# A change to a kernel

A Trainium2 kernel in raw Bass. Each change is traced through the code before it is run; then its result is given, and at the end why.

## The inputs

From the reference program:

~~~python
D_MODEL = 1024
BATCH = 1
SEQ = 256
DEPTH = 2
N_MIXERS = 2
N_CONV_LAYERS = (DEPTH + 1) // 2
N_ATTN_LAYERS = DEPTH // 2
D_FF = 2816
CONV_WIDTH = 31
DIFF_HEAD_DIM = 64
N_DIFF_HEADS = D_MODEL // (2 * DIFF_HEAD_DIM)
Q_BLOCK = 128
EPS = 1e-6
kernel_name = "hybrid_conformer_conv_diff_attn_macaron"
_drawn_inputs = setup_inputs
def setup_inputs(seed: int = 0) -> dict:
    key = jax.random.key(seed)
    ks = jax.random.split(key, 24)
    D, F, W, H, d = D_MODEL, D_FF, CONV_WIDTH, N_DIFF_HEADS, DIFF_HEAD_DIM
    NC, NA = N_CONV_LAYERS, N_ATTN_LAYERS
    nrm = lambda k, shape, s: jax.random.normal(k, shape, jnp.float32) * s
    gain = lambda k, shape: 1.0 + nrm(k, shape, 0.02)
    return {
        "x": nrm(ks[0], (BATCH, SEQ, D), 1.0),
        "ffn_norm": gain(ks[1], (DEPTH, 2, D)),
        "ffn_w_in": nrm(ks[2], (DEPTH, 2, D, 2 * F), D ** -0.5),
        "ffn_w_out": nrm(ks[3], (DEPTH, 2, F, D), F ** -0.5),
        "mix_norm": gain(ks[4], (DEPTH, D)),
        "conv_w_in": nrm(ks[5], (NC, D, 2 * D), D ** -0.5),
        "conv_b_in": nrm(ks[6], (NC, 2 * D), 0.02),
        "conv_dw": nrm(ks[7], (NC, W, D), W ** -0.5),
        "conv_dw_b": nrm(ks[8], (NC, D), 0.02),
        "conv_ln_g": gain(ks[9], (NC, D)),
        "conv_ln_b": nrm(ks[10], (NC, D), 0.02),
        "conv_w_out": nrm(ks[11], (NC, D, D), D ** -0.5),
        "conv_b_out": nrm(ks[12], (NC, D), 0.02),
        "attn_w_qkv": nrm(ks[13], (NA, D, 3 * D), D ** -0.5),
        "attn_q_norm": gain(ks[14], (NA, d)),
        "attn_k_norm": gain(ks[15], (NA, d)),
        "attn_lq1": nrm(ks[16], (NA, d), 0.1),
        "attn_lk1": nrm(ks[17], (NA, d), 0.1),
        "attn_lq2": nrm(ks[18], (NA, d), 0.1),
        "attn_lk2": nrm(ks[19], (NA, d), 0.1),
        "attn_subln_g": gain(ks[20], (NA, 2 * d)),
        "attn_w_out": nrm(ks[21], (NA, D, D), D ** -0.5),
    }
def setup_inputs(seed=0):
    import zlib
    import numpy as np
    out = dict(_drawn_inputs(seed))
    spreads = {}
    factors = {'ffn_norm': 3.373,
     'mix_norm': 2.917,
     'conv_b_in': 3.73,
     'conv_ln_g': 3.484,
     'conv_ln_b': 3.742,
     'attn_q_norm': 7.459,
     'attn_k_norm': 7.827,
     'attn_subln_g': 6.488}
    for name, (base, spread) in spreads.items():
        noise = np.random.default_rng([zlib.crc32(name.encode()), seed]).standard_normal(out[name].shape)
        drawn = base * np.exp(spread * noise) if base else spread * noise
        out[name] = __import__('jax').numpy.asarray(drawn.astype(out[name].dtype))
    for name, factor in factors.items():
        out[name] = (out[name] * factor).astype(out[name].dtype)
    return out
~~~

## The kernel

This version passes the check below. Parts that the changes do not touch are left out, as marked.

~~~python
import math
from contextlib import ExitStack
import numpy as np
import concourse.bass as bass
from concourse import mybir
ALU = mybir.AluOpType
ACT = mybir.ActivationFunctionType
F32 = mybir.dt.float32
F32R = mybir.dt.float32r
AX_X = mybir.AxisListType.X
P = 128
D = 1024
T = 256
TT = T // P
# ... lines 15 to 18 left out
H = 8
DH = 64
# ... lines 21 to 27 left out
BANK = 512
# ... lines 29 to 72 left out
PAIR = 2
GROUP = 4
TURNOVER = 14
SC_SLOTS = 3
AT_SLOTS = 8
# ... lines 78 to 81 left out
def trunk(nc, x, ffn_norm, mix_norm, conv_b_in, conv_b_out,
          attn_q_norm, attn_k_norm, attn_lq1, attn_lk1, attn_lq2, attn_lk2, attn_subln_g,
          shape_first, shape_dist, conv_table, conv_diags, units, out):
    with ExitStack() as ctx:
        def sb(name, shape, dt=F32):
            return ctx.enter_context(nc.sbuf_tensor(name, shape, dt))
        def sem(name):
            return ctx.enter_context(nc.semaphore(name))
        raw = [sb(f"raw{i}", [P, UNIT]) for i in range(RAW)]
        w_hi = [sb(f"w_hi{i}", [P, UNIT], F32R) for i in range(RING)]
        w_lo = [sb(f"w_lo{i}", [P, UNIT], F32R) for i in range(RING)]
        xs = sb("xs", [P, TT, D])
        xg = sb("xg", [P, TT, D])
        gain = sb("gain", [P, 2, D])
        a_hi = sb("a_hi", [P, KT, T], F32R)
        a_lo = sb("a_lo", [P, KT, T], F32R)
        h_hi = sb("h_hi", [P, 2, 2, T], F32R)
        h_lo = sb("h_lo", [P, 2, 2, T], F32R)
        hs = sb("hs", [P, 2, TT, CH])
        hid, sil = hs[:, 0, :, :], hs[:, 1, :, :]
        first = sb("first", [P, P + KT])
        ident = first[:, 0:P]
        gain0 = first[:, P:P + KT]
        dist = sb("dist", [P, 2 * P])[:, :]
        ss = sb("ss", [P, 6, TT, 2])
        rstd = sb("rstd", [P, 6, TT])
        msq = sb("msq", [P, 6, TT])
        exponent = sb("exponent", [P, 8])
        diags = sb("diags", [P, DIAG_RING, HALF_COLS])
        mix = sb("mix", [P, MIX])
        junk = mix[:, 0:2 * BANK].rearrange("p (t n) -> p t n", t=TT)
        acc = ctx.enter_context(nc.psum_tensor("acc", [P, 4, BANK], F32))
        pg = ctx.enter_context(nc.psum_tensor("pg", [P, 2, BANK], F32))
        pt = ctx.enter_context(nc.psum_tensor("pt", [P, 2, BANK], F32))
        at = 0
        ab = mix[:, at:at + TT * BANK].rearrange("p (t n) -> p t n", t=TT)
        at += TT * BANK
        sg = sil
        up = mix[:, at:at + VK * (PAD + T)].rearrange("p (k n) -> p k n", k=VK)
        at += VK * (PAD + T)
        up2 = mix[:, at:at + GROUPS * (LAG + P)].rearrange("p (g n) -> p g n", g=GROUPS)
        at += GROUPS * (LAG + P)
        cv = mix[:, at:at + KT * T].rearrange("p (k n) -> p k n", k=KT)
        at += KT * T
        cv2 = cv[:, VK:KT, :].rearrange("p k (h n) -> p (k h) n", h=2)
        table = mix[:, at:at + KT * ROWS + GROUPS]
        chan = mix[:, at:at + KT * ROWS].rearrange("p (k w) -> p k w", k=KT)
        at += KT * ROWS
        group_b = mix[:, at:at + GROUPS]
        at += GROUPS
        b_out = mix[:, at:at + D]
        at += D
        bn = mix[:, at:at + 48].rearrange("p (t a s) -> p t a s", t=2, a=4)
        at += 48
        mv = mix[:, at:at + 4].rearrange("p (t a) -> p t a", t=2)
        at += 4
        ln_v, ln_r, ln_b = mix[:, at:at + 2], mix[:, at + 2:at + 4], mix[:, at + 4:at + 6]
        at += 6
        warm = mix[:, at:at + 1]
        at += 1
        assert at <= MIX
        b_in = xg
        hT = cv[:, 0:2, :]
        at = 0
        qT = mix[:, at:at + H * T].rearrange("p (h n) -> p h n", h=H)
        at += H * T
        kT = mix[:, at:at + H * T].rearrange("p (h n) -> p h n", h=H)
        at += H * T
        vv = mix[:, at:at + TT * D].rearrange("p (t n) -> p t n", t=TT)
        at += TT * D
        spread = diags.rearrange("p r n -> p (r n)")
        aT = spread[:, 0:AT_SLOTS * T].rearrange("p (s b n) -> p s b n", s=AT_SLOTS, b=TT)
        sc = spread[:, AT_SLOTS * T:(AT_SLOTS + 2 * SC_SLOTS) * T].rearrange("p (s c n) -> p s c n", s=SC_SLOTS, c=2)
        bias = hs[:, 1, :, :]
        o_sb = gain[:, 0, :].rearrange("p (t n) -> p t n", t=TT)
        small = mix[:, at:at + 448]
        at += 448
        assert at <= MIX
        gq = small[:, 0:2]
        gs = small[:, 2:3]
        lam4 = small[:, 4:4 + 4 * DH].rearrange("p (a d) -> p a d", a=4)
        lsum = small[:, 260:262]
        nlam = small[:, 262:263]
        grp = small[:, 264:280].rearrange("p (t g) -> p t g", t=TT)
        grr = small[:, 364:380].rearrange("p (t g) -> p t g", t=TT)
        lprod = small[:, 300:364]
        mx = small[:, 380:386].rearrange("p (s c) -> p s c", s=SC_SLOTS)
        sm = small[:, 386:392].rearrange("p (s c) -> p s c", s=SC_SLOTS)
        fac = small[:, 392:395]
# ... lines 171 to 178 stand in the diff
        unit_begun = sem("unit_begun")
        x_loaded = [[sem(f"x_loaded{half}{t}") for t in range(TT)] for half in range(2)]
        first_loaded = sem("first_loaded")
        dist_loaded = sem("dist_loaded")
        warm_set = sem("warm_set")
        quarter_ready = [[sem(f"quarter_ready{n}{k}") for k in range(4)] for n in range(PIECED)]
        even_hi_done = sem("even_hi_done")
        even_lo_done = sem("even_lo_done")
        tile_hi_done = sem("tile_hi_done")
        tile_lo_done = sem("tile_lo_done")
        gain_loaded = [sem("gain_loaded0"), sem("gain_loaded1")]
        x_ready = sem("x_ready")
        xg_ready = sem("xg_ready")
        turned = sem("turned")
        a_hi_done = sem("a_hi_done")
        a_lo_done = sem("a_lo_done")
        ss_done = sem("ss_done")
        mean_done = sem("mean_done")
        power_done = sem("power_done")
        exponent_set = sem("exponent_set")
        chunk_done = sem("chunk_done")
        silu_done = sem("silu_done")
        chunk_out = sem("chunk_out")
        hid_turned = sem("hid_turned")
        h_hi_done = sem("h_hi_done")
        h_lo_done = sem("h_lo_done")
        acc_done = sem("acc_done")
        out_stored = sem("out_stored")
        step = sem("step")
        table_loaded = sem("table_loaded")
        b_out_loaded = sem("b_out_loaded")
        diag_loaded = [sem(f"diag_loaded{i}") for i in range(DIAG_RING)]
        diag_loaded_again = [sem(f"diag_loaded_again{i}") for i in range(DIAG_RING)]
        diag_used = sem("diag_used")
        cv_taken = sem("cv_taken")
        bin_loaded = [sem("bin_loaded0"), sem("bin_loaded1")]
        sig_done = sem("sig_done")
        ab_done = sem("ab_done")
        u_turned = sem("u_turned")
        pad_zero = sem("pad_zero")
        u_placed = sem("u_placed")
        tap_done = sem("tap_done")
        product_done = sem("product_done")
        pair_summed = sem("pair_summed")
        c_turned = sem("c_turned")
        ln_b_set = sem("ln_b_set")
        ln_done = [sem(f"ln_done{j}") for j in range(KT // 2)]
        n_turned = sem("n_turned")
        act_done = sem("act_done")
        s_hi_done = sem("s_hi_done")
        s_lo_done = sem("s_lo_done")
        at_loaded = sem("at_loaded")
        lam_sum = sem("lam_sum")
        lam_exp = sem("lam_exp")
        qkv_out = sem("qkv_out")
        bias_set = sem("bias_set")
        o_placed = sem("o_placed")
        qn_done = sem("qn_done")
        q_turned = sem("q_turned")
        q_placed = sem("q_placed")
        sc_done = sem("sc_done")
        mx_done = sem("mx_done")
        ex_done = sem("ex_done")
        pr_done = sem("pr_done")
        p_turned = sem("p_turned")
        p_placed = sem("p_placed")
        o_done = sem("o_done")
        osq_done = sem("osq_done")
        on_done = sem("on_done")
        on_turned = sem("on_turned")
        o_hi_done = sem("o_hi_done")
        o_lo_done = sem("o_lo_done")
        block = ctx.enter_context(nc.Block())
        def sums(g):
            return acc[:, 2 + g % 2, 0:P]
        def by_tensor(s, c):
            return c == FCH - 1 or s == 0 and c < FIRST_CHUNKS
        def out_factors(of, g, t):
# ... lines 257 to 261 left out
        def first_turn(block, k):
            if block == 0:
                return (pt[:, 0, 0:P], pt[:, 1, 0:P], acc[:, 1, 0:P], acc[:, 3, 0:P])[k]
            cols = slice(k % 2 * P, (k % 2 + 1) * P)
            return (pg[:, k // 2, cols], pt[:, k // 2, cols], acc[:, 1 + k // 2 * 2, cols])[block - 1]
        def by_parity(j):
            return (pg, pt)[j // 2][:, j % 2, :].rearrange("p (i n) -> p i n", i=2)
# ... lines 269 to 271 left out
        def norm_turn(kt):
            if kt < 2:
                return acc[:, 2 * kt, 0:T]
            return (pg[:, 1, :], pt[:, 0, :], pt[:, 1, :])[kt // 2 - 1][:, kt % 2 * T:(kt % 2 + 1) * T]
        @block.sync
        def _(sp):
# ... lines 278 to 284 left out
            def load_quarter(n, k):
                cols = slice(k * BANK, (k + 1) * BANK)
                sp.dma_start(raw[n][:, cols], units[n][:, cols]).then_inc(quarter_ready[n][k], 16)
            def load_x(half, t):
                cols = slice(half * BANK, (half + 1) * BANK)
# ... lines 290 to 312 left out
        def _(pool):
# ... lines 314 to 324 left out
            def set_bias(h):
                if h >= 2:
                    pool.wait_ge(mx_done, 2 * h - 2)
                nc.gpsimd.tensor_scalar(bias[:, h % 2, :], dist, -2.0 ** (-8.0 * (h + 1) / H), None, ALU.mult).then_inc(bias_set, 1)
# ... lines 329 to 332 left out
            for n, (kind, a, t) in enumerate(POWERS):
# ... lines 334 to 341 left out
                if kind == "turn" and a == CONV:
                    for half in range(2):
                        pool.wait_ge(turned, 4 * CONV + 2 * half + 2)
                        cols = slice(half * BANK, (half + 1) * BANK)
# ... lines 346 to 373 left out
                if kind == "turn" and a == CONV + 1:
                    pool.wait_ge(x_ready, 4 * (CONV + 1))
                    with nc.allow_non_contiguous_dma(reason="per-feature vectors, once"):
                        for c in range(2):
                            for b, v in enumerate((attn_q_norm, attn_k_norm)):
                                pool.dma_start(gq[c * DH:(c + 1) * DH, b:b + 1],
# ... lines 380 to 384 left out
        def _(pe):
# ... lines 386 to 398 left out
            def first_unit(n, part, banks, hooks={}, i=0, norm=None):
# ... lines 400 to 408 left out
                for j, (k, t) in enumerate(pieces):
# ... lines 410 to 424 left out
                    cols = slice(k * BANK, (k + 1) * BANK)
                    tok = slice(t * P, (t + 1) * P)
# ... lines 427 to 429 left out
            def second_unit(s, n, left, first, last, hooks={}, i=0, by_tile=False):
                unit_ready(n, i)
                hi, lo = w_hi[n % RING], w_lo[n % RING]
                def part(k, t, halves, end, begins):
                    s_hi, s_lo = left(k)
                    tok = slice(t * P, (t + 1) * P)
                    moves = [(hi[:, k * D + h * BANK:k * D + (h + 1) * BANK],
                              lo[:, k * D + h * BANK:k * D + (h + 1) * BANK]) for h in halves]
                    products([acc[:, 2 * t + h, :] for h in halves], s_hi[:, tok], s_lo[:, tok], moves,
# ... lines 439 to 465 left out
            def warm_up(count):
                for _ in range(count):
                    pe.matmul(pg[:, 0, :], h_hi[:, 0, 0, 0:P], h_hi[:, 0, :, :].rearrange("p k n -> p (k n)"),
# ... lines 469 to 477 left out
            def ffn(s):
                f, u, o0 = FFN0[s], UNIT0[s], OUT0[s]
                banks = [pg[:, t, :] for t in range(TT)]
                banks0 = [acc[:, 2 * t, :] for t in range(TT)]
# ... lines 482 to 512 left out
            def conv(s):
# ... lines 514 to 524 left out
                for c in range(chunks):
                    banks = [(acc if c % 2 else pg)[:, t, :] for t in range(TT)]
# ... lines 527 to 541 left out
                            pe.wait_ge(diag_loaded_again[h % DIAG_RING], 16 * (h // DIAG_RING))
                        for i in range(SHIFTS // 2):
                            b = h % 2 * (SHIFTS // 2) + i
                            mm = pe.matmul(sums(g), diags[:, h % DIAG_RING, i * P:(i + 1) * P],
                                           up2[:, g, LAG - b:LAG - b + P], start=b == 0, stop=b == SHIFTS - 1)
                        mm.then_inc(diag_used, 1)
                def turn_group(g):
                    pe.wait_ge(cv_taken, g + 1)
                    k, half = VK + g // 2, g % 2
                    at = k % 2 * P + half * PC
                    return pe.transpose(by_parity(k // 2)[:, :, at:at + PC], cv2[:, g, :], ident)
                def turn_tile(k):
                    if k < DVE_TILES:
                        pe.wait_ge(tap_done, TAPS_DONE[k | 1 if k < 2 else k])
                    else:
                        pe.wait_ge(pair_summed, PAIRS)
                    for i in range(2):
                        mm = pe.transpose(by_parity(k // 2)[:, i, k % 2 * P:(k % 2 + 1) * P],
                                          cv[:, k, :].rearrange("p (m i) -> p i m", i=2)[:, i, :], ident)
                    return mm
                pe.wait_ge(pad_zero, 2)
                taps(0)
                taps(1)
                turn_u(chunks - 1)
                taps(2)
                taps(3)
                pe.wait_ge(u_placed, KT)
                taps(4)
                taps(5)
                for g in range(3):
                    turn_group(g)
                turn_group(3).then_inc(c_turned, 1)
                taps(6)
                turn_tile(0)
                turn_tile(1).then_inc(c_turned, 1)
                taps(7)
                turn_tile(2)
                turn_tile(3).then_inc(c_turned, 1)
                for g in range(4, 7):
                    turn_group(g)
                turn_group(7).then_inc(c_turned, 1)
                def norm_back(j):
                    pe.wait_ge(ln_done[j], 2)
                    for k in range(2):
                        for i in range(2):
                            mm = pe.transpose(norm_turn(2 * j + k)[:, i * P:(i + 1) * P],
                                              xg[:, i, (2 * j + k) * P:(2 * j + k + 1) * P], ident)
                    mm.then_inc(n_turned, 1)
                def keep_warm(count):
                    spare = w_hi[(u + 2 * chunks) % RING]
                    for _ in range(count):
                        pe.matmul(acc[:, 1, :], spare[:, 0:P], spare[:, 0:BANK], start=True, stop=True)
                unit_ready(u + 2 * chunks)
                keep_warm(13)
                norm_back(0)
                norm_back(1)
                keep_warm(3)
                for w in range(KT // 2 - 1):
                    hooks = {0: lambda w=w: pe.wait_ge(s_lo_done, 2 * w + 1), 2: lambda w=w: pe.wait_ge(s_lo_done, 2 * w + 2)}
                    if w == 0:
                        hooks[1] = lambda: pe.wait_ge(act_done, 2)
                        hooks[3] = lambda: norm_back(2)
                    if w == 1:
                        hooks[1] = lambda: norm_back(3)
                    second_unit(s, u + 2 * chunks + w, a_left(w), w == 0, False, hooks)
                pe.wait_ge(s_lo_done, KT)
                second_unit(s, u + 2 * chunks + KT // 2 - 1, a_left(KT // 2 - 1), False, True)
            def attn(s):
                u = UNIT0[s]
                reads = ({}, {})
                def pt_free(bank):
                    for name, reader in (("q", q_placed), ("p", p_placed), ("v", o_placed), ("o", o_lo_done)):
                        if name in reads[bank]:
                            pe.wait_ge(reader, reads[bank][name])
                def turn_q(m, t):
                    pe.wait_ge(qn_done, TT * m + t + 1)
                    pt_free(t)
                    for k in range(GROUP):
                        mm = pe.transpose(pt[:, t, k * P:(k + 1) * P],
# ... lines 621 to 640 stand in the diff
                    for b in range(n % TT + 1):
                        mm = pe.transpose(pt[:, 0, b * P:(b + 1) * P], sc[:, n % SC_SLOTS, 0, b * P:(b + 1) * P], ident)
                    mm.then_inc(p_turned, 1)
                    reads[0]["p"] = n + 1
                def values(n):
                    h, t = divmod(n, TT)
                    pe.wait_ge(p_placed, n + 1)
                    pe.wait_ge(qkv_out, 2 * (VALUES[h // GROUP] + 1))
                    pt_free(1)
                    for b in range(t + 1):
                        mm = pe.matmul(pt[:, 1, 0:P], aT[:, n % AT_SLOTS, b, :], vv[:, b, h * P:(h + 1) * P],
                                       start=b == 0, stop=b == t)
                    mm.then_inc(o_done, 1)
                    reads[1]["v"] = n + 1
                def turn_o(g, t):
                    pe.wait_ge(on_done, TT * g + t + 1)
                    pt_free(t)
                    for k in range(OUT_GROUPS[g][1]):
                        mm = pe.transpose(pt[:, t, k * P:(k + 1) * P], out_heads(o_sb[:, t, :], g)[:, k * P:(k + 1) * P], ident)
# ... lines 660 to 678 stand in the diff
                        pe.wait_ge(qkv_out, 2 * (c - 1))
                    if c == 0:
                        enter(s, banks)
                        continue
                    for part in range(2):
# ... lines 684 to 695 stand in the diff
                pe.wait_ge(o_lo_done, 3)
                second_unit(s, u + 14, a_left(2), False, False,
                            {1: lambda: turn_o(1, 1), 2: lambda: (turn_o(2, 0), pe.wait_ge(o_lo_done, 4)), 3: lambda: turn_o(2, 1)}, by_tile=True)
                pe.wait_ge(o_lo_done, 6)
                second_unit(s, u + 15, a_left(3), False, True)
            pe.wait_ge(warm_set, 1)
            warm_up(WARM[0])
            pe.wait_ge(first_loaded, 16)
            turn(0, 0, 0)
            warm_up(WARM[1])
            for s, (kind, _, _, _) in enumerate(STAGES):
                {"ffn": ffn, "conv": conv, "attn": attn}[kind](s)
        @block.scalar
        def _(act):
            def round_half(n, half, i=0):
                if half == 0:
                    act.wait_ge(raw_ready[n % RAW], 16 * (n // RAW + (n % RAW >= PIECED)) + i * (16 * RING // RAW))
                    if n >= RING:
                        act.wait_ge(unit_begun, n - RING + 2 + i * RING)
                cols = slice(half * HALF, (half + 1) * HALF)
                nc.scalar.copy(w_hi[n % RING][:, cols], raw[n % RAW][:, cols]).then_inc(hi_done, 1)
            def tick(n, i=0, mid=None):
                if n + AHEAD < UNITS:
                    round_half(n + AHEAD, 0, i)
                if mid is not None:
                    mid()
                if n + AHEAD < UNITS:
                    round_half(n + AHEAD, 1, i)
            def turn(r, half, t):
                act.wait_ge(turned, 4 * r + 2 * half + t + 1)
                nc.scalar.copy(a_hi[:, 4 * half:4 * half + 4, t * P:(t + 1) * P],
                               pt[:, t, :].rearrange("p (k n) -> p k n", k=4)).then_inc(a_hi_done, 1)
            def square(r, half, t):
                if r == 0:
                    act.wait_ge(x_loaded[half][t], 16)
                else:
                    act.wait_ge(x_ready, 4 * (r - 1) + 2 * half + t + 1)
                if 4 * r + 2 * half + t >= 2:
                    act.wait_ge(ss_done, 4 * r + 2 * half + t - 1)
                nc.scalar.activation(junk[:, t, :], xs[:, t, half * BANK:(half + 1) * BANK], ACT.Square,
                                     accum_out=ss[:, r, t, half:half + 1]).then_inc(ss_done, 1)
            def enter(s):
                n = UNIT0[s] + AHEAD
                for half in range(2):
                    for t in range(TT):
                        turn(s, half, t)
                    for t in range(TT):
                        square(s, half, t)
                    round_half(n, half)
            def ffn(s):
                f, u, c0 = FFN0[s], UNIT0[s], CHUNK0[s]
                def gate(c, i=0):
                    for t in range(TT):
                        act.wait_ge(chunk_done, 2 * (c0 + c) + t + 1 + i * 4)
                        src = pg[:, t, 0:CH] if c else acc[:, 2 * t, 0:CH]
                        nc.scalar.activation(sil[:, t, :], src, ACT.Silu,
                                             scale=rstd[:, s, t:t + 1]).then_inc(silu_done, 1)
                def hidden(c, i=0):
                    act.wait_ge(hid_turned, FCH * f + c + 1 + i * 2)
                    nc.scalar.copy(h_hi[:, c % 2, :, :].rearrange("p k n -> p (k n)"),
                                   pt[:, 0, :] if by_tensor(s, c) else hT.rearrange("p k n -> p (k n)")).then_inc(h_hi_done, 1)
                if s == 0:
                    def tile(half, t, k):
                        act.wait_ge(turned, 2 * half + t + 1)
                        kt = 4 * half + k
                        nc.scalar.activation(a_hi[:, kt, t * P:(t + 1) * P], first_turn(2 * half + t, k), ACT.Copy,
                                             scale=gain0[:, kt:kt + 1]).then_inc(a_hi_done if k == 3 else tile_hi_done, 1)
                    def quarter(n, k):
                        act.wait_ge(quarter_ready[n][k], 16)
                        cols = slice(k * BANK, (k + 1) * BANK)
                        nc.scalar.copy(w_hi[n][:, cols], raw[n][:, cols]).then_inc(hi_done if k % 2 else even_hi_done, 1)
                    act.wait_ge(warm_set, 1)
                    nc.scalar.activation(warm, h_hi[:, 0, 0, 0:1].bitcast(F32), ACT.Silu)
                    act.wait_ge(first_loaded, 16)
                    tile(0, 0, 0)
                    quarter(0, 0)
                    tile(0, 0, 1)
                    quarter(0, 1)
# ... lines 774 to 820 left out
            def conv(s):
# ... lines 822 to 839 left out
                def take(g):
                    act.wait_ge(diag_used, 2 * (g + 1))
                    nc.scalar.activation(cv2[:, g, :], sums(g), ACT.Identity, bias=group_b[:, g:g + 1]).then_inc(cv_taken, 1)
                def products(p0, p1):
                    if p0 == 0:
                        act.wait_ge(chunk_out, 2 * (c0 + chunks))
                    for p in range(p0, p1):
                        if p >= 3:
                            act.wait_ge(pair_summed, p - 2)
                        for j in range(2 * p, min(2 * p + 2, W)):
                            dst, src = pair_at(p)[:, j % 2 * T:(j % 2 + 1) * T], up[:, DVE_TILES, j:j + T]
                            weight = chan[:, DVE_TILES, j:j + 1]
                            if j == 0:
                                mm = nc.scalar.activation(dst, src, ACT.Identity, bias=chan[:, DVE_TILES, W:W + 1], scale=weight)
# ... lines 854 to 879 left out
                for i in range(2):
                    nc.scalar.activation(xg[:, i, T:2 * T], by_parity(1)[:, i, :], ACT.Identity,
                                         bias=ln_b[:, i:i + 1], scale=ln_r[:, i:i + 1]).then_inc(ln_done[1], 1)
                def silu(kt):
                    if kt % 2 == 0:
                        act.wait_ge(n_turned, kt // 2 + 1)
                    nc.scalar.activation(cv[:, kt, :].rearrange("p (m i) -> p i m", i=2),
                                         norm_turn(kt).rearrange("p (i m) -> p i m", i=2),
                                         ACT.Silu, bias=chan[:, kt, W + 2:W + 3], scale=chan[:, kt, W + 1:W + 2]).then_inc(act_done, 1)
# ... lines 889 to 894 left out
            def attn(s):
                u, c0 = UNIT0[s], CHUNK0[s]
                def take(c, t):
                    act.wait_ge(chunk_done, 2 * (c0 + c) + t + 1)
                    src = acc[:, 2 + t, :] if c % 2 else pg[:, t, :]
# ... lines 900 to 909 left out
                def place_q(m, t):
# ... lines 911 to 913 left out
                    for a, dst in enumerate((qT, kT)):
                        mm = nc.scalar.activation(dst[:, PAIR * m:PAIR * (m + 1), t * P:(t + 1) * P],
                                                  pt[:, t, a * CH:(a + 1) * CH].rearrange("p (k n) -> p k n", k=PAIR), ACT.Copy,
                                                  scale=gq[:, a:a + 1])
                    mm.then_inc(q_placed, 1)
                def exps(n):
                    keys = (n % TT + 1) * P
                    act.wait_ge(mx_done, n + 1)
                    for c in range(2):
                        mm = nc.scalar.activation(sc[:, n % SC_SLOTS, c, 0:keys], sc[:, n % SC_SLOTS, c, 0:keys], ACT.Exp, scale=-1.0,
                                                  bias=mx[:, n % SC_SLOTS, c:c + 1], accum_out=sm[:, n % SC_SLOTS, c:c + 1])
                    mm.then_inc(ex_done, 1)
                def place_p(n):
                    keys = (n % TT + 1) * P
# ... lines 928 to 930 left out
                    nc.scalar.copy(aT[:, n % AT_SLOTS, :, :].rearrange("p b n -> p (b n)")[:, 0:keys],
                                   pt[:, 0, 0:keys]).then_inc(p_placed, 1)
                def place_o(n):
                    h, t = divmod(n, TT)
# ... lines 935 to 1067 left out
        def _(dve):
# ... lines 1069 to 1075 left out
            def rest_half(n, half, i=0):
                dve.wait_ge(hi_done, 2 * n + half + 1 + i * 2 * RING)
                cols = slice(half * HALF, (half + 1) * HALF)
# ... lines 1079 to 1087 left out
            def update(r, half, t, scale):
                cols = slice(half * BANK, (half + 1) * BANK)
                dve.wait_ge(acc_done, 4 * (r - 1) + 2 * half + t + 1)
                nc.vector.scalar_tensor_tensor(out=xs[:, t, cols], in0=acc[:, 2 * t + half, :], scalar=scale,
                                               in1=xs[:, t, cols], op0=ALU.mult, op1=ALU.add).then_inc(x_ready, 1)
            def times_gain(r, half, t):
                cols = slice(half * BANK, (half + 1) * BANK)
# ... lines 1095 to 1097 left out
            def turn_rest(r, half, t):
                dve.wait_ge(a_hi_done, 4 * r + 2 * half + t + 1)
                dst = (slice(None), slice(4 * half, 4 * half + 4), slice(t * P, (t + 1) * P))
# ... lines 1101 to 1106 left out
            def enter(s, scale):
                if s == 0:
                    def tile(half, t, k):
# ... lines 1110 to 1115 left out
                        tok = slice(t * P, (t + 1) * P)
# ... lines 1117 to 1120 left out
                    def quarter(n, k):
# ... lines 1122 to 1125 left out
                        cols = slice(k * BANK, (k + 1) * BANK)
# ... lines 1127 to 1171 left out
            def ffn(s):
                f, u, c0, o0 = FFN0[s], UNIT0[s], CHUNK0[s], OUT0[s]
                def gated(c, i=0):
                    for t in range(TT):
                        dve.wait_ge(silu_done, 2 * (FCH * f + c) + t + 1 + i * 4)
                        src = pg[:, t, CH:2 * CH] if c else acc[:, 2 * t, CH:2 * CH]
# ... lines 1178 to 1220 left out
            def conv(s):
                u, c0 = UNIT0[s], CHUNK0[s]
                chunks = STAGES[s][3]
                def glu(c):
                    src = acc if c % 2 else pg
# ... lines 1226 to 1236 left out
                def dve_sum(k, j):
                    if AT_CHUNK[2] - (LATE if k == 2 else 0) <= j < W - 1:
                        return pg[:, k // 2, k % 2 * T:(k % 2 + 1) * T]
# ... lines 1240 to 1275 left out
                both(AT_CHUNK[2], W)
                for j in range(W - LATE, W):
                    tap(2, j)
                    if j in (W - 5, W - 3):
                        rest_half(u + 6 + AHEAD, (j - W + 5) // 2)
                assert tapped[:DVE_TILES] == TAPS_DONE
                def stats(j):
                    for i in range(2):
                        mm = nc.vector.bn_stats(bn[:, i, j, :], by_parity(j)[:, i, :])
                    return mm
                for n, j in enumerate((2, 0, 1, 3)):
                    dve.wait_ge(c_turned, n + 1)
                    mm = stats(j)
                link(mm)
                for i in range(2):
                    mm = nc.vector.bn_aggr(mv[:, i, :], bn[:, i, :, :])
                link(mm)
                nc.vector.tensor_scalar(ln_v, mv[:, :, 1], EPS, None, ALU.add).then_inc(mean_done, 1)
                power_ready("ln", 0, 0)
                nc.vector.scalar_tensor_tensor(out=ln_b, in0=mv[:, :, 0], scalar=-1.0, in1=ln_r,
                                               op0=ALU.mult, op1=ALU.mult).then_inc(ln_b_set, 1)
                def norm(j):
                    for i in range(2):
                        nc.vector.tensor_scalar(xg[:, i, j * T:(j + 1) * T], by_parity(j)[:, i, :], mv[:, i, 0:1],
                                                ln_r[:, i:i + 1], ALU.subtract, ALU.mult).then_inc(ln_done[j], 1)
                def rest(kt):
                    dve.wait_ge(s_hi_done, kt + 1)
                    nc.vector.tensor_tensor(a_lo[:, kt, :], cv[:, kt, :], a_hi[:, kt, :].bitcast(F32),
                                            ALU.subtract).then_inc(s_lo_done, 1)
                norm(0)
                norm(2)
                rest(0)
                rest(1)
                norm(3)
                for kt in range(2, KT):
                    rest(kt)
                    if kt < 4:
                        rest_half(u + 7 + AHEAD, kt % 2)
                dve.wait_ge(b_out_loaded, 16)
                for t in range(TT):
                    mm = nc.vector.tensor_tensor(xs[:, t, :], xs[:, t, :], b_out, ALU.add)
                link(mm)
                for w in range(3):
                    tick(u + 2 * chunks + w)
            def attn(s):
                u = UNIT0[s]
                def lambdas():
                    dve.wait_ge(at_loaded, 16 * 9)
                    link(nc.vector.tensor_scalar(gq[:, 0:1], gq[:, 0:1], DH ** -0.5, None, ALU.mult))
                    for a in range(2):
                        link(nc.vector.tensor_tensor(lprod, lam4[:, 2 * a, :], lam4[:, 2 * a + 1, :], ALU.mult))
                        mm = nc.vector.reduce_sum(lsum[:, a:a + 1], lprod, AX_X)
                        if a == 0:
                            link(mm)
                    mm.then_inc(lam_sum, 1)
                def groups(src, t, n):
                    return src[:, t, :].rearrange("p (g d) -> p g d", d=n)
                def halves(a):
                    return xg[:, a, :].rearrange("p (t n) -> p t n", t=TT)
                def norm(scaled, factors, n, done):
                    g = factors.shape[-1]
                    factors = factors.rearrange("p (g a) -> p g a", a=1).to_broadcast([P, g, n])
                    scaled = scaled.rearrange("p (g d) -> p g d", d=n)
                    nc.vector.tensor_tensor(scaled, scaled, factors, ALU.mult).then_inc(done, 1)
                def mean_squares(squared, g, n, under):
                    link(nc.vector.reduce_sum(g, squared.rearrange("p (g d) -> p g d", d=n), AX_X))
                    nc.vector.tensor_scalar(g, g, under / n, under * EPS, ALU.mult, ALU.add).then_inc(mean_done, 1)
                def mean_qk(m, t):
                    dve.wait_ge(qkv_out, 2 * Q_AND_K[m] + t + 1)
                    mean_squares(halves(1)[:, t, :], grp[:, t, :], DH, 1.0)
                def norm_qk(m, t):
                    power_ready("qk", m, t)
                    norm(halves(0)[:, t, :], grr[:, t, :], DH, qn_done)
                def mean_out(g, t):
                    dve.wait_ge(osq_done, TT * g + t + 1)
                    mean_squares(out_heads(halves(1)[:, t, :], g), out_factors(gro, g, t), P, (1.0 - LAMBDA_INIT) ** -2)
                def norm_out(g, t):
                    power_ready("out", g, t)
                    norm(out_heads(o_sb[:, t, :], g), out_factors(grro, g, t), P, on_done)
                def biased(n):
                    h, t = divmod(n, TT)
                    keys = (t + 1) * P
                    dve.wait_ge(sc_done, n + 1)
                    dve.wait_ge(bias_set, h + 1)
                    if n >= SC_SLOTS:
# ... lines 1361 to 1367 stand in the diff
                    keys = (n % TT + 1) * P
                    slot = n % SC_SLOTS
                    dve.wait_ge(ex_done, n + 1)
                    f = fac[:, slot:slot + 1]
                    link(nc.vector.reciprocal(rs[:, n % 8, :], sm[:, slot, :]))
                    link(nc.vector.tensor_scalar(f, rs[:, n % 8, 1:2], sm[:, slot, 0:1], nlam, ALU.mult, ALU.mult))
                    nc.vector.scalar_tensor_tensor(out=sc[:, slot, 0, 0:keys], in0=sc[:, slot, 1, 0:keys],
                                                   scalar=f, in1=sc[:, slot, 0, 0:keys],
                                                   op0=ALU.mult, op1=ALU.add).then_inc(pr_done, 1)
                def rest_o(g, t):
                    h0, count = OUT_GROUPS[g]
                    dve.wait_ge(o_hi_done, TT * g + t + 1)
                    dst = (slice(None), slice(h0, h0 + count), slice(t * P, (t + 1) * P))
                    nc.vector.scalar_tensor_tensor(out=a_lo[dst], in0=pt[:, t, 0:count * P].rearrange("p (k n) -> p k n", k=count),
                                                   scalar=gs, in1=a_hi[dst].bitcast(F32), op0=ALU.mult,
                                                   op1=ALU.subtract).then_inc(o_lo_done, 1)
                lambdas()
                rest_half(u + 5, 0)
                mean_qk(0, 0)
                dve.wait_ge(lam_exp, 1)
                link(nc.vector.tensor_tensor(nlam, lsum[:, 1:2], lsum[:, 0:1], ALU.subtract))
                link(nc.vector.tensor_scalar(nlam, nlam, -LAMBDA_INIT, None, ALU.add))
                mean_qk(0, 1)
                norm_qk(0, 0)
                rest_half(u + 5, 1)
                norm_qk(0, 1)
                tick(u + 2)
                tick(u + 3)
                biased(0)
                rest_half(u + 8, 0)
                biased(1)
                mean_qk(1, 0)
                combined(0)
                combined(1)
                norm_qk(1, 0)
                biased(2)
                mean_qk(1, 1)
                biased(3)
                combined(2)
                norm_qk(1, 1)
                combined(3)
                rest_half(u + 8, 1)
                rest_half(u + 9, 0)
                biased(4)
                mean_qk(2, 0)
                mean_qk(2, 1)
                combined(4)
                norm_qk(2, 0)
                biased(5)
                norm_qk(2, 1)
                rest_half(u + 9, 1)
                combined(5)
                biased(6)
                rest_half(u + 10, 0)
                biased(7)
                combined(6)
                biased(8)
                rest_half(u + 10, 1)
                combined(7)
                biased(9)
                combined(8)
                rest_half(u + 11, 0)
                combined(9)
                biased(10)
                rest_half(u + 11, 1)
                combined(10)
                biased(11)
                tick(u + 8)
                combined(11)
                rest_half(u + 13, 0)
                mean_qk(3, 0)
                mean_qk(3, 1)
                norm_qk(3, 0)
                mean_out(0, 0)
                norm_qk(3, 1)
                mean_out(0, 1)
                norm_out(0, 0)
                rest_half(u + 13, 1)
                norm_out(0, 1)
# ... lines 1447 to 1533 left out
        args.append(nc.dram_tensor(name, a.shape, F32, kind="ExternalInput").ap())
# ... lines 1535 to 1537 left out
        args.append(nc.dram_tensor(name, a.shape, mybir.dt.from_np(a.dtype), kind="ExternalInput").ap())
# ... lines 1539 to 1545 left out
~~~

## The check

Each version is built for the chip and then run in the instruction-level simulator with its race detector on. The run must end, and the outputs must be finite and agree with the reference within bounds. A version can fail by a data race, a semaphore race, a deadlock, NaN or inf, wrong values, a read of memory that it has not written, or a refusal by the build. The simulator fills memory that was never written with NaN and refuses most reads of bytes that still belong to an earlier tile.

## Change 1, to the kernel above

~~~diff
--- before.py
+++ after.py
@@ -171,8 +171,9 @@
         rs = small[:, 396:412].rearrange("p (s c) -> p s c", s=8)
         gro = small[:, 412:428].rearrange("p (t g) -> p t g", t=TT)
         grro = small[:, 428:444].rearrange("p (t g) -> p t g", t=TT)
-        def score_banks(n):
-            return acc if n < TURNOVER else pg
+        def score_bank(n, c):
+            t = n % TT
+            return (acc if n < TURNOVER else pg)[:, c, t * P:(2 * t + 1) * P]
         raw_ready = [sem(f"raw_ready{i}") for i in range(RAW)]
         hi_done = sem("hi_done")
         lo_done = sem("lo_done")
@@ -621,20 +622,19 @@
                                           xg[:, 0, t * BANK + k * P:t * BANK + (k + 1) * P], ident)
                     mm.then_inc(q_turned, 1)
                     reads[t]["q"] = TT * m + t + 1
-                def scores(n):
-                    h, t = divmod(n, TT)
-                    keys = (t + 1) * P
-                    if h % PAIR == 0 and t == 0:
+                def scores(h):
+                    if h % PAIR == 0:
                         pe.wait_ge(q_placed, 2 * (h // PAIR + 1))
-                    if n == TURNOVER:
+                    if TT * h == TURNOVER:
                         pe.wait_ge(qkv_out, 2 * (Q_AND_K[3] + 1))
-                    if n >= 1:
-                        pe.wait_ge(mx_done, n)
-                    for c in range(2):
-                        d = slice(c * DH, (c + 1) * DH)
-                        mm = pe.matmul(score_banks(n)[:, c, 0:keys], qT[d, h, t * P:(t + 1) * P],
-                                       kT[d, h, 0:keys], start=True, stop=True)
-                    mm.then_inc(sc_done, 1)
+                    if h:
+                        pe.wait_ge(mx_done, TT * h)
+                    for t in range(TT):
+                        for c in range(2):
+                            d = slice(c * DH, (c + 1) * DH)
+                            mm = pe.matmul(score_bank(TT * h + t, c), qT[d, h, t * P:(t + 1) * P],
+                                           kT[d, h, 0:(t + 1) * P], start=True, stop=True)
+                        mm.then_inc(sc_done, 1)
                 def turn_p(n):
                     pe.wait_ge(pr_done, n + 1)
                     pt_free(0)
@@ -660,19 +660,18 @@
                     mm.then_inc(on_turned, 1)
                     reads[t]["o"] = TT * g + t + 1
                 hooks = {(3, 0): lambda: turn_q(0, 0), (3, 2): lambda: turn_q(0, 1), (3, 6): lambda: scores(0),
-                         (4, 2): lambda: scores(1), (4, 5): lambda: scores(2), (4, 7): lambda: turn_p(0),
-                         (5, 1): lambda: turn_p(1), (5, 2): lambda: (scores(3), turn_q(1, 0)),
-                         (5, 6): lambda: (turn_p(2), turn_q(1, 1)), (6, 0): lambda: (turn_p(3), scores(4)),
-                         (6, 3): lambda: scores(5), (6, 7): lambda: turn_p(4),
-                         (7, 1): lambda: (turn_q(2, 0), scores(6), turn_q(2, 1)), (7, 5): lambda: (turn_p(5), scores(7)),
-                         (8, 0): lambda: scores(8), (8, 1): lambda: turn_p(6), (8, 2): lambda: (values(0), scores(9)),
-                         (8, 3): lambda: values(1), (8, 4): lambda: turn_p(7), (8, 5): lambda: (values(2), scores(10)),
-                         (8, 6): lambda: turn_p(8), (8, 7): lambda: values(3), (9, 0): lambda: turn_p(9),
-                         (9, 1): lambda: (values(4), scores(11)), (9, 2): lambda: values(5), (9, 3): lambda: turn_p(10),
+                         (4, 6): lambda: scores(1), (4, 7): lambda: turn_p(0),
+                         (5, 1): lambda: turn_p(1), (5, 2): lambda: turn_q(1, 0),
+                         (5, 6): lambda: (turn_p(2), turn_q(1, 1)), (6, 0): lambda: turn_p(3), (6, 1): lambda: scores(2),
+                         (6, 7): lambda: turn_p(4),
+                         (7, 1): lambda: (turn_q(2, 0), scores(3), turn_q(2, 1)), (7, 5): lambda: turn_p(5),
+                         (8, 0): lambda: scores(4), (8, 1): lambda: turn_p(6), (8, 2): lambda: values(0),
+                         (8, 3): lambda: values(1), (8, 4): lambda: turn_p(7), (8, 5): lambda: values(2),
+                         (8, 6): lambda: turn_p(8), (8, 7): lambda: (values(3), scores(5)), (9, 0): lambda: turn_p(9),
+                         (9, 1): lambda: values(4), (9, 2): lambda: values(5), (9, 3): lambda: turn_p(10),
                          (9, 4): lambda: values(6), (9, 7): lambda: values(7), (10, 0): lambda: turn_p(11),
                          (10, 7): lambda: turn_q(3, 0), (11, 1): lambda: turn_q(3, 1),
-                         (11, 3): lambda: (turn_o(0, 0), scores(12)), (11, 4): lambda: turn_o(0, 1),
-                         (11, 5): lambda: scores(13)}
+                         (11, 3): lambda: (turn_o(0, 0), scores(6)), (11, 4): lambda: turn_o(0, 1)}
                 for c in range(6):
                     banks = [(acc[:, 2 + t, :] if c % 2 else pg[:, t, :]) for t in range(TT)]
                     if c >= 2:
@@ -684,12 +683,12 @@
                         first_unit(u + 2 * c + part, part, banks,
                                    {at: do for (unit, at), do in hooks.items() if unit == 2 * c + part})
                 turn_p(12)
-                scores(14)
+                scores(7)
                 pe.wait_ge(o_lo_done, 2)
                 pe.wait_ge(qkv_out, 2 * 6)
                 pe.wait_ge(mx_done, TURNOVER)
                 second_unit(s, u + 12, a_left(0), True, False,
-                            {1: lambda: (values(8), scores(15)), 2: lambda: (values(9), turn_p(13)), 3: lambda: (values(10), turn_p(14))})
+                            {1: lambda: values(8), 2: lambda: (values(9), turn_p(13)), 3: lambda: (values(10), turn_p(14))})
                 second_unit(s, u + 13, a_left(1), False, False,
                             {0: lambda: values(11), 1: lambda: values(12), 2: lambda: (turn_p(15), values(13)), 3: lambda: (values(14), turn_o(1, 0))})
                 values(15)
@@ -1361,7 +1360,7 @@
                         dve.wait_ge(p_turned, n - SC_SLOTS + 1)
                     for c in range(2):
                         mm = nc.vector.tensor_tensor_reduce(
-                            sc[:, n % SC_SLOTS, c, 0:keys], score_banks(n)[:, c, 0:keys], bias[:, h % 2, 2 * P - keys:2 * P],
+                            sc[:, n % SC_SLOTS, c, 0:keys], score_bank(n, c), bias[:, h % 2, 2 * P - keys:2 * P],
                             -1.0, HUGE, ALU.add, ALU.min, mx[:, n % SC_SLOTS, c:c + 1])
                     mm.then_inc(mx_done, 1)
                 def combined(n):
~~~

### Trace

1. The diff, in order.
   - Helper: `score_banks(n)` becomes `score_bank(n, c)`, which returns columns `t*P:(2*t+1)*P` of bank c in `acc` (n < 14) or `pg`.
   - `scores(n)` becomes `scores(h)`: one `mx_done` wait per head, four matmuls, two `sc_done` increments.
   - Hooks: 14 per-block calls become seven per-head calls, some moved to (4,6), (6,1) and (8,7).
   - Tail: `scores(14)` becomes `scores(7)`, and `scores(15)` leaves the hook of `second_unit(u + 12)`.
   - DVE `biased` reads `score_bank(n, c)` in place of the old slice.

2. Shapes. For t=0 the slice is 0:128, with 128 keys. For t=1 it is 128:384, with 256 keys. The matmul's `kT[d, h, 0:(t + 1) * P]` is 128 or 256 wide, and `sc[..., 0:keys]` and `bias[..., 2*P-keys:2*P]` match. Column 384 is below `BANK` = 512, so each output stays in one 2 KiB bank. The t=0 and t=1 bytes are disjoint. Shapes close.

3. Accumulation bits. Both blocks use `start=True, stop=True` in the same bank. The t=1 start clears the written bits of the bank. Does that harm t=0? By the Trainium skill's PSUM page only bits are cleared, not data, and t=0 has no later accumulating matmul. This closes.

4. Counts. `scores(h)` increments `sc_done` to 2h+1 and then 2h+2. For h=0 the values are 1 and 2; for h=3, 7 and 8; for h=7, 15 and 16. `biased(n)` waits for `sc_done` >= n+1, so biased(6) needs 7 and biased(7) needs 8. The total stays 16, and PE is the only visible incrementer, in order. No semaphore race appears.

5. Could the moved calls deadlock?
   - scores(1) at (4,6) waits for `mx_done` 2, that is biased(0) and biased(1). These need `sc_done` 1 and 2, both given by scores(0) at (3,6). Fine.
   - scores(2) at (6,1) waits for 4. On DVE, biased(3) follows combined(0), combined(1), norm_qk(1,0), biased(2) and mean_qk(1,1), and for n=3 it needs `p_turned` >= 1. turn_p(0) at (4,7) gives that, and combined(0) stands ahead of biased(3). Fine.
   - scores(3) at (7,1) waits for 6: biased(5) needs `p_turned` 3, from turn_p(2) at (5,6), and `sc_done` 6, from scores(2). turn_q(2,0) stands before it and waits for norm_qk(2,0), which DVE issues after combined(4). turn_p(4) at (6,7) already requires combined(4). Fine.
   - scores(4) at (8,0) waits for 8: biased(7) needs `p_turned` 5, from (6,7). Fine.
   - scores(5) at (8,7) waits for 10: biased(9) needs `p_turned` 7, from turn_p(6) at (8,1). Fine.
   - scores(6) at (11,3) waits for 12: biased(11) needs `p_turned` 9, from turn_p(8) at (8,6). Fine.
   - scores(7) waits for `mx_done` 14; the old scores(14) did the same at the same place. Later DVE calls are in left-out lines, but removing the wait for 15 only loosens PE. No cycle is seen.

6. Reuse between heads. scores(h) overwrites both column ranges after `mx_done` >= 2h, so both readers of head h-1 are done. Head 7 goes to `pg` banks 0 and 1. Its wait `TT * h == TURNOVER` (2*7 = 14) keeps the `qkv_out` condition. The `second_unit` writes to `acc` follow `pe.wait_ge(mx_done, TURNOVER)`, which is 14 and covers n=0..13. Chunks use `acc[:, 2 + t]` or `pg` while the earlier scores sit in `acc` 0 and 1. These cross-head and cross-unit uses close.

7. Inside one head: is the t=1 write ordered with DVE's read of t=0? The old code ran `pe.wait_ge(mx_done, n)` before every block, so scores(1) waited for biased(0). The new wait is `if h: pe.wait_ge(mx_done, TT * h)`, outside the t loop. Trace h=0:
   - PE: t=0, c=0 into `acc[:, 0, 0:128]`; t=0, c=1 into `acc[:, 1, 0:128]`; `sc_done` = 1.
   - PE next, with no wait: t=1, c=0 into `acc[:, 0, 128:384]`; t=1, c=1 into `acc[:, 1, 128:384]`; `sc_done` = 2.
   - DVE biased(0): waits for `sc_done` >= 1 and `bias_set` >= 1, then reads `acc[:, 0, 0:128]` and `acc[:, 1, 0:128]`.
   The value 1 releases DVE while PE is free to write the same two banks.

8. Could another wait hold biased(0) back until `sc_done` = 2? Its printed waits are `sc_done` n+1 and `bias_set` h+1, with a `p_turned` wait only for n >= `SC_SLOTS`. Before it DVE runs `tick(u + 3)`, which may delay it but does not tie it to the t=1 matmuls. For h=3, biased(6) waits for `sc_done` 7 and `p_turned` 4, and turn_p(3) is issued at (6,0), before scores(3) at (7,1). For h=7, biased(14) waits for `sc_done` 15 and `p_turned` 12, from turn_p(11) at (10,0). Neither orders t=1 with the read. The reverse direction is missing too, since PE takes no `mx_done` between blocks.

9. Does column disjointness save it? The Trainium skill's PSUM page says that two engines in the same bank and 32-partition quadrant at once collide even at disjoint columns, with an error and wrong reads; the guard must be by bank. Both accesses cover all 128 partitions, so every quadrant is shared. The pair stands unordered in all eight heads, in `acc` banks 0 and 1 and, for head 7, in `pg` banks 0 and 1.

10. Is the overlap real in time? When DVE is already waiting, it is released right after the t=0 matmuls and reads bank 0 just as PE streams 256 columns of t=1 into bank 0. An ordering-based detector needs no such luck, since no chain joins the two.

11. Weighing. Shapes, counts, cross-head reuse and progress all hold. Bytes do not overlap, so finite values would likely be right if no collision were modelled. The fault met first is the first head's unordered pair: the PE write of `acc[:, 0, 128:384]` against the DVE read of `acc[:, 0, 0:128]`. The forecast is a PSUM bank conflict reported as a data race.

Verdict before the run: it fails with a data race (chance of passing: 7 in 100).

### Result

The version failed with a data race.

~~~text
PsumBankConflict: PSUM bank conflict (core 0): DVE READ(acc) and the earlier PE WRITE(acc) both use PSUM bank 0, partitions 0-31, and nothing orders them: the earlier instruction is PE instruction #3068 and engine DVE is only synchronized with PE instructions through #3067.
Prior Instruction I-3137 :  PE Matmult out=[dt.float32@acc_set+128:[[2048, 128], [1, 256]]] in=[dt.float32@mix_set+2048:[[7552, 64], [1, 256]], dt.float32@mix_set+128:[[7552, 64], [1, 128]]] start_tensor_calc=True stop_tensor_calc=True tile_size=(64, 128) tile_position=(0, 0) 
Current Instruction I-6988 : DVE TENSOR_TENSOR_REDUCE_ADD_MIN wait:S[bias_set]>=1 out=[dt.float32@diags_set+2048:[[4096, 128], [1, 128]], dt.float32@mix_set+6524:[[7552, 128], [1, 1]]] in=[dt.float32@acc_set:[[2048, 128], [1, 128]], dt.float32@hs_set+640:[[1024, 128], [1, 128]], 300000000000000000000000000000000000000, -1] isa_opcode=174 verify=True op_name=TENSOR_TENSOR_REDUCE_ADD_MIN rd1_en=True subdim=0 shape=CustomDveShape.TTSS imm2=0.0 row=1 perf_max=0 stateful=False 
~~~

## Trying a fix

Steps 7 and 9 found it: I-3137, PE #3068, is head 0's t=1, c=0 write at `acc+128`; I-6988's `sc_done` wait covers only #3067. `biased` must wait for the head's last block. One bank per t would put two row tiles in one bank.

~~~diff
--- before.py
+++ after.py
@@ -1355,5 +1355,5 @@
                     h, t = divmod(n, TT)
                     keys = (t + 1) * P
-                    dve.wait_ge(sc_done, n + 1)
+                    dve.wait_ge(sc_done, TT * (h + 1))
                     dve.wait_ge(bias_set, h + 1)
                     if n >= SC_SLOTS:
~~~

With `TT * (h + 1)` both readers of a head follow its four matmuls, in `acc` and in `pg`, while `mx_done` still guards the next head. No wait stands between the two blocks in `scores(h)`, so the higher count adds no cycle on PE, and `sc_done` still ends at 16. What remains is the order of the moved hooks against the scalar engine's left-out calls, a modest risk of deadlock. Chance of passing: 86 in 100.

The patched version passed the check.

The run confirms the raised `sc_done` count and that the moved hooks end without a deadlock; the patched version was not run on a chip. The patch cures the fault: an even block's reader now waits for the head's second block too, while an odd block's count is as before. It gives up any overlap of that read with the t=1 matmuls and keeps the per-head calls. That `biased` "must" wait for the head's last block is too strong: a PE wait on `mx_done` between the two blocks, as in the old code, would also order the pair (not run with the moved calls). No printed wait now needs the odd counts of `sc_done`.

## Why change 1 failed

The deciding rule is in the message and in the Trainium skill's PSUM page: order two engines by bank and quadrant, not by address. Before the change, `pe.wait_ge(mx_done, n)` kept block t=1 from starting until block t=0 of the same head had been read. A chip would be at risk too: overlapping accesses raise `PSUM_COLLISION` and can return wrong reads (not run).

The trace in hindsight. The forecast was right. Steps 7 and 9 decided it: the missing `mx_done` wait between blocks, then the bank rule at disjoint columns. The message names exactly the pair of step 11.

Step 7 is false where it says the old code waited "before every block": the wait stood under `if n >= 1`, so 15 of the 16 blocks had it. Step 1 has the same slip: its "one `mx_done` wait per head" is false for head 0, since `if h:` skips it there.

Step 9's "unordered in all eight heads" is unproven. Only heads 0, 3 and 7 were traced, and the left-out DVE `tick` and other left-out waits could order later heads. Step 8's claim about `tick(u + 3)` rested on the same hidden body; the result settles it for head 0. The patched version keeps the hooks of step 5, so its pass supports their freedom from deadlock there.

To carry over. When a change removes a wait between accesses to one PSUM bank and quadrant, check that any two accesses there by different engines are still ordered, one way or the other, even where their columns differ.
